# A change to a kernel

A Trainium2 kernel in Tile. Each change is traced through the code before it is run; then its result is given, and at the end why.

## The inputs

From the reference program:

~~~python
D_MODEL = 2048
BATCH = 1
SEQ = 512
DEPTH = 1
ATTN_HEAD_DIM = 64
D_ATTN = D_MODEL // 2
N_ATTN_HEADS = D_ATTN // ATTN_HEAD_DIM
ROT_DIM = ATTN_HEAD_DIM // 4
ROPE_THETA = 500000.0
DILATED_PATTERNS = ((128, 1), (512, 4), (2048, 16))
ATTN_BLOCK = 128
SSM_HEAD_DIM = 64
D_SSM = D_MODEL // 2
N_SSM_HEADS = D_SSM // SSM_HEAD_DIM
SSM_GROUPS = 4
SSM_STATE = 128
CONV_WIDTH = 4
SSD_CHUNK = 128
D_CONV = D_SSM + 2 * SSM_GROUPS * SSM_STATE
DT_MIN = 1e-3
DT_MAX = 1e-1
D_MIX = D_ATTN + D_SSM
D_IN = 3 * D_ATTN + D_SSM + D_CONV + N_SSM_HEADS
N_MEM = 256
N_CROSS_HEADS = 4
CROSS_HEAD_DIM = 128
D_CROSS = N_CROSS_HEADS * CROSS_HEAD_DIM
D_FF = 4 * D_MODEL
EPS = 1e-6
kernel_name = "hymba_ssd_dilated_attn_memxattn_sqrelu"
_drawn_inputs = setup_inputs
def setup_inputs(seed: int = 0) -> dict:
    key = jax.random.key(seed)
    ks = jax.random.split(key, 26)
    f32 = jnp.float32
    def nrm(k, shape, scale):
        return jax.random.normal(k, shape, f32) * scale
    def gain(k, shape):
        return 1.0 + 0.02 * jax.random.normal(k, shape, f32)
    dt0 = jnp.exp(jax.random.uniform(ks[9], (DEPTH, N_SSM_HEADS), f32, math.log(DT_MIN), math.log(DT_MAX)))
    return {
        "x": nrm(ks[0], (BATCH, SEQ, D_MODEL), 1.0),
        "mem": nrm(ks[1], (BATCH, N_MEM, D_MODEL), 1.0),
        "positions": jnp.broadcast_to(jnp.arange(SEQ, dtype=jnp.int32), (BATCH, SEQ)),
        "g_mix": gain(ks[2], (DEPTH, D_MODEL)),
        "w_in": nrm(ks[3], (DEPTH, D_MODEL, D_IN), D_MODEL ** -0.5),
        "g_q": gain(ks[4], (DEPTH, ATTN_HEAD_DIM)),
        "g_k": gain(ks[5], (DEPTH, ATTN_HEAD_DIM)),
        "g_attn_out": gain(ks[6], (DEPTH, D_ATTN)),
        "conv_w": nrm(ks[7], (DEPTH, CONV_WIDTH, D_CONV), CONV_WIDTH ** -0.5),
        "conv_b": nrm(ks[8], (DEPTH, D_CONV), 0.02),
        "dt_bias": dt0 + jnp.log(-jnp.expm1(-dt0)),
        "a_log": jnp.log(jax.random.uniform(ks[10], (DEPTH, N_SSM_HEADS), f32, 1.0, 16.0)),
        "d_skip": 1.0 + 0.1 * jax.random.normal(ks[11], (DEPTH, N_SSM_HEADS), f32),
        "g_ssm_out": gain(ks[12], (DEPTH, D_SSM)),
        "w_out": nrm(ks[13], (DEPTH, D_MIX, D_MODEL), D_MIX ** -0.5),
        "g_cross": gain(ks[14], (DEPTH, D_MODEL)),
        "g_mem": gain(ks[15], (DEPTH, D_MODEL)),
        "w_cq": nrm(ks[16], (DEPTH, D_MODEL, D_CROSS), D_MODEL ** -0.5),
        "w_ckv": nrm(ks[17], (DEPTH, D_MODEL, 2 * D_CROSS), D_MODEL ** -0.5),
        "g_cq": gain(ks[18], (DEPTH, CROSS_HEAD_DIM)),
        "g_ck": gain(ks[19], (DEPTH, CROSS_HEAD_DIM)),
        "w_co": nrm(ks[20], (DEPTH, D_CROSS, D_MODEL), D_CROSS ** -0.5),
        "g_mlp": gain(ks[21], (DEPTH, D_MODEL)),
        "w_up": nrm(ks[22], (DEPTH, D_MODEL, D_FF), D_MODEL ** -0.5),
        "w_down": nrm(ks[23], (DEPTH, D_FF, D_MODEL), D_FF ** -0.5),
    }
def setup_inputs(seed=0):
    import zlib
    import numpy as np
    out = dict(_drawn_inputs(seed))
    spreads = {}
    factors = {'g_q': 5.86,
     'g_k': 5.041,
     'g_attn_out': 5.111,
     'conv_b': 3.896,
     'g_ssm_out': 5.409,
     'g_cross': 8.0,
     'g_mem': 8.0,
     'g_cq': 8.0,
     'g_ck': 8.0,
     'g_mlp': 10.027}
    for name, (base, spread) in spreads.items():
        noise = np.random.default_rng([zlib.crc32(name.encode()), seed]).standard_normal(out[name].shape)
        drawn = base * np.exp(spread * noise) if base else spread * noise
        out[name] = jnp.asarray(drawn.astype(out[name].dtype))
    for name, factor in factors.items():
        out[name] = (out[name] * factor).astype(out[name].dtype)
    return out
~~~

## The kernel

This version passes the check below. Parts that the changes do not touch are left out, as marked.

~~~python
from contextlib import ExitStack
import numpy as np
import concourse.bass as bass
import concourse.tile as tile
from concourse import mybir
from concourse._compat import with_exitstack
F32 = mybir.dt.float32
F32R = mybir.dt.float32r
I32 = mybir.dt.int32
AF = mybir.ActivationFunctionType
OP = mybir.AluOpType
AX = mybir.AxisListType
S = 512
D = 2048
NT = 4
NK = 16
# ... lines 17 to 22 stand in the diff
C_COL, C_ID, C_TRI, C_FREQ, C_SEL, C_ROW, C_MASK = 0, 192, 320, 448, 456, 472, 640
C_COLS = 1152
COL_VECTORS = (("g_mix", 16), ("g_cross", 16), ("g_mem", 16), ("g_mlp", 16), ("g_attn_out", 8), ("g_ssm_out", 8),
               ("g_cq", 1), ("g_ck", 1), ("conv_b", 16))
def pack_vectors(inputs):
# ... lines 28 to 30 left out
    for name, n in COL_VECTORS:
        c[:, o:o + n] = inputs[name][0].reshape(n, 128).T
        o += n
    for w in range(4):
        c[:, o:o + 16] = inputs["conv_w"][0, w].reshape(16, 128).T
        o += 16
    c[:, o:o + 8] = np.repeat(inputs["d_skip"][0].reshape(8, 2).T, 64, axis=0)
# ... lines 38 to 52 left out
def pack_rows(w, n):
    k, m = w.shape
    return np.ascontiguousarray(w.reshape(k // 256, 2, 128, m // n, n).transpose(3, 0, 2, 1, 4))
# ... lines 56 to 58 left out
def pack_up(w):
    k, m = w.shape
    t = w.reshape(k // 512, 2, 2, 128, m // 256, 2, 128).transpose(4, 0, 3, 5, 2, 1, 6)
    return np.ascontiguousarray(np.stack([t[:, :, :, 1, 0], t[:, :, :, 0, 0], t[:, :, :, 0, 1], t[:, :, :, 1, 1]], axis=3))
def pack(inputs):
    w = inputs["w_in"][0]
    v = np.concatenate([w[:, 2048:3072], w[:, 6144:6160]], axis=1)
    return {
        "vec": pack_vectors(inputs),
        "x": np.ascontiguousarray(inputs["x"][0]),
        "xT": np.ascontiguousarray(inputs["x"][0].T),
        "memT": np.ascontiguousarray(inputs["mem"][0].T.reshape(8, 2, 128, 256).transpose(0, 2, 1, 3)),
        "pos": np.ascontiguousarray(inputs["positions"][0].reshape(4, 128).T),
        "wqk": pack_rows(w[:, :2048], 512),
        "wv0": pack_rows(v[:, :320], 320),
        "wv1": pack_rows(v[:, 320:640], 320),
        "wv2": pack_rows(v[:, 640:], 400),
        "wzx": pack_cols(w[:, 3072:6144]),
        "wout": pack_rows(inputs["w_out"][0], 512),
        "wcq": pack_rows(inputs["w_cq"][0], 512),
# ... lines 79 to 89 stand in the diff
    cp = ctx.enter_context(tc.tile_pool(name="cp", bufs=1))
    wp = ctx.enter_context(tc.tile_pool(name="wp", bufs=2))
    dp = ctx.enter_context(tc.tile_pool(name="dp", bufs=1, space=bass.MemoryType.DRAM))
    sp = ctx.enter_context(tc.tile_pool(name="sp", bufs=4))
    pp = ctx.enter_context(tc.tile_pool(name="pp", bufs=8, space=bass.MemoryType.PSUM))
    bp = ctx.enter_context(tc.tile_pool(name="bp", bufs=NBUF))
    mixer = ExitStack()
    bq = mixer.enter_context(tc.tile_pool(name="bq", bufs=NBUFQ))
    def big(dtype=F32):
        return bp.tile([128, 512], dtype, name="b", tag="b")
    def scratch():
        return bq.tile([128, 512], F32, name="q", tag="q")
    def small(w, name="s"):
        return sp.tile([128, w], F32, name=name, tag=f"s{w}", bufs=4 if w > 32 else 12)
    def bank(tag="aux"):
        return pp.tile([128, 512], F32, name=tag, tag=tag, bufs=MMB if tag == "mm" else 8 - MMB)
    def h3(ap, a):
        return ap.rearrange("p (a b) -> p a b", a=a)
    act.preload_act_table_set("natural_log_exp_and_others")
    cst = cp.tile([128, C_COLS], F32, name="cst")
    nc.sync.dma_start(cst[:, :C_ID], vec[:, :C_ID])
    ident = cst[:, C_ID:C_ID + 128]
    nmask = cst[:, C_MASK:C_MASK + 512]
    tri = cst[:, C_TRI:C_TRI + 128]
    ones = cp.tile([128, 128], F32, name="ones")
    nc.gpsimd.memset(ones, 1.0)
    for _ in range(WARM):
        pe.matmul(bank()[:, :128], ones, ones, start=True, stop=True)
# ... lines 118 to 124 left out
    c_attn, c_ssm, c_ck, c_cb, dsk = (cols[n] for n in ("g_attn_out", "g_ssm_out", "g_ck", "conv_b", "d_skip"))
    c_cw = [cols[f"w{i}"] for i in range(4)]
    gq_b, gk_b = cst[:, C_ROW:C_ROW + 64], cst[:, C_ROW + 64:C_ROW + 128]
# ... lines 128 to 136 left out
        dve.scalar_tensor_tensor(dst, t, 1.5, y, op0=OP.add, op1=OP.mult)
    def rsqrt_bank(ps, n):
        v, y, t = big(), big(), big()
        dve.tensor_scalar(v, ps, 1.0 / n, EPS, op0=OP.mult, op1=OP.add)
        act.activation(y, v, AF.Ln)
        act.activation(y, y, AF.Exp, scale=-0.5)
        act.activation(t, y, AF.Square)
        dve.scalar_tensor_tensor(t, t, -0.5, v, op0=OP.mult, op1=OP.mult)
        dve.scalar_tensor_tensor(y, t, 1.5, y, op0=OP.add, op1=OP.mult)
        return y
    def split(src, w=512):
        hi, lo = big(F32R), big(F32R)
        act.activation(hi[:, :w], src, AF.Copy)
        dve.tensor_tensor(lo[:, :w], src, hi[:, :w].bitcast(F32), OP.subtract)
        return hi, lo
    def split_scaled(ps, col, w=512):
        hi, lo = big(F32R), big(F32R)
        act.activation(hi[:, :w], ps, AF.Copy, scale=col)
        dve.scalar_tensor_tensor(lo[:, :w], ps, col, hi[:, :w].bitcast(F32), op0=OP.mult, op1=OP.subtract)
        return hi, lo
    def load(src):
        a, n = src.shape[1], src.shape[2]
        raw = wp.tile([128, 1024], F32, name="wr", tag="wr", bufs=WR)[:, :a * n]
        nc.sync.dma_start(h3(raw, a), src)
        return raw, a, a * n
    def weights(src):
        with tc.high_priority(PRI):
            raw, a, n = src if isinstance(src, tuple) else load(src)
            hi = wp.tile([128, 1024], F32R, name="wh", tag="wh", bufs=WH)[:, :n]
            lo = wp.tile([128, 1024], F32R, name="wl", tag="wl", bufs=WH)[:, :n]
            act.activation(hi, raw, AF.Copy)
            dve.tensor_tensor(lo, raw, hi.bitcast(F32), OP.subtract)
        return h3(hi, a), h3(lo, a)
    def mm3(ps, l, r, start, stop):
# ... lines 171 to 179 stand in the diff
            ahd = ahead[k // 2] if k // 2 < len(ahead) else w[k // 2]
# ... lines 181 to 191 stand in the diff
        nk = len(acts)
        for k in range(0, nk, 8):
            wh, wl = weights(w[k // 8])
            for kk in range(8):
                mm3(ps, (wh[:, kk, :], wl[:, kk, :]), acts[k + kk], k + kk == 0, k + kk == nk - 1)
        return ps
    def transposes(dst, srcs):
        for i, src in enumerate(srcs):
            pe.transpose(dst[:, i * 128:i * 128 + src.shape[0]], src, ident)
    def token_sums(sq, nt):
        p, s = bank(), small(nt, "ts")
        for t in range(nt):
            pe.matmul(p[:, t:t + 1], sq[:, t * 128:t * 128 + 128], onec, start=True, stop=True)
        dve.tensor_copy(s, p[:, :nt])
        return s
    xt_raw, ahead, ahead_1 = [], [], []
# ... lines 208 to 223 stand in the diff
    rb = cp.tile([128, 512], F32, name="rb")
    def split_h(i):
        if i == 0:
            hi = wp.tile([128, 1024], F32R, name="wh", tag="wh", bufs=WH)
            lo = wp.tile([128, 1024], F32R, name="wl", tag="wl", bufs=WH)
            ahead[0] = h3(hi, 2), h3(lo, 2)
        for d in range(2 * i, 2 * i + 2):
            hT.append(split_scaled(xt_raw[d], c_mix[:, d:d + 1]))
            if i == 0:
                w = slice(d * 512, d * 512 + 512)
                act.activation(hi[:, w], first[:, w], AF.Copy)
                dve.tensor_tensor(lo[:, w], first[:, w], hi[:, w].bitcast(F32), OP.subtract)
    sel = cp.tile([32, 16], F32R, name="sel")
    def first_chunk(i):
        for d in range(2 * i, 2 * i + 2):
            act.activation(xt_raw[d], xt_raw[d], AF.Square)
# ... lines 240 to 262 left out
    def ts(out_, in_, a, b=None, op0=OP.mult, op1=OP.add):
# ... lines 264 to 274 left out
    for e in (24, 17, 10):
# ... lines 276 to 279 left out
        r_ += [ts(jk, ang, 2.0 ** -e, MAGIC), ts(jk, jk, MAGIC, op0=OP.subtract), stt(ang, jk, -(2.0 ** e), ang),
               ts(red, jk, m_hi) if e == 24 else stt(red, jk, m_hi, red), stt(red, jk, m_lo, red)]
    r_ += [tt(ang, ang, red, OP.add), ts(jk, ang, 1.0 / TWO_PI, MAGIC), ts(jk, jk, MAGIC, op0=OP.subtract)]
    p1 = 6.28125
    p2 = float(np.round((TWO_PI - p1) * 2.0 ** 21) / 2.0 ** 21)
    p3 = float(TWO_PI - p1 - p2)
    r_ += [stt(ang, jk, -pc, ang) for pc in (p1, p2, p3)]
    r_ += [ts(ang, ang, 0.25), tt(zz, ang, ang), ts(sn, zz, 1.0 / 362880.0)]
    r_ += [stt(sn, sn, cf, zz, OP.add, OP.mult) for cf in (-1.0 / 5040.0, 1.0 / 120.0, -1.0 / 6.0)]
    r_ += [stt(sn, sn, 1.0, ang, OP.add, OP.mult), ts(cs, zz, -1.0 / 3628800.0)]
    r_ += [stt(cs, cs, cf, zz, OP.add, OP.mult) for cf in (1.0 / 40320.0, -1.0 / 720.0, 1.0 / 24.0, -0.5)]
    r_ += [ts(cs, cs, 1.0, op0=OP.add)]
    for _ in range(2):
        r_ += [tt(zz, sn, sn), stt(sn, sn, 2.0, cs, OP.mult, OP.mult), ts(cs, zz, -2.0, 1.0)]
    r_ += [cpy(rope_c[:, :, i, :], h3(cs, 4)) for i in range(2)]
# ... lines 295 to 301 stand in the diff
            with tc.manual_schedule():
                ps = gemm_rows(hT, wqk[0], ahead=ahead, hooks=(split_h, first_chunk))
            token_norm()
        sq = small(32, "sqh")
        qn = []
        for t in range(NT):
            q, b = big(), big()
            qn.append(q)
            act.activation(q, ps[t], AF.Copy)
            act.activation(b, q, AF.Square)
            dve.tensor_reduce(sq[:, t * 8:t * 8 + 8], h3(b, 8), AX.X, OP.add)
        rs = small(32, "rs")
        rxb = rx[:, :, None].to_broadcast([128, 4, 8])
        dve.tensor_tensor(h3(sq, 4), h3(sq, 4), rx2[:, :, None].to_broadcast([128, 4, 8]), OP.mult)
        rsqrt(rs, sq, 64)
        dve.tensor_tensor(h3(rs, 4), h3(rs, 4), rxb, OP.mult)
        for t in range(NT):
            q3 = h3(qn[t], 8)
            dve.tensor_tensor(q3, q3, rs[:, t * 8:t * 8 + 8, None].to_broadcast([128, 8, 64]), OP.mult)
            dve.tensor_tensor(q3, q3, g_b[:, None, :].to_broadcast([128, 8, 64]), OP.mult)
            q4 = q3[:, :, 0:16].rearrange("p h (a b) -> p h a b", a=2)
            ta, tb = small(128, "ta"), small(128, "tb")
            ta4 = ta.rearrange("p (h a b) -> p h a b", h=8, a=2)
            tb4 = tb.rearrange("p (h a b) -> p h a b", h=8, a=2)
            dve.tensor_tensor(ta4, q4, rope_c[:, t, None, :, :].to_broadcast([128, 8, 2, 8]), OP.mult)
            for i in range(2):
# ... lines 328 to 333 stand in the diff
            o = big()
# ... lines 335 to 348 stand in the diff
            if h0 == 10:
                dve.scalar_tensor_tensor(dtr[:, t, :], ps[t][:, 384:400], rx[:, t:t + 1], dtb, op0=OP.mult, op1=OP.add)
            for h in range(nh):
                V[t, h0 + h] = b[:, h * 64:h * 64 + 64]
    dt = cp.tile([128, 4, 16], F32, name="dt")
    dtf, dtrf = dt.rearrange("p a b -> p (a b)"), dtr.rearrange("p a b -> p (a b)")
    u, s1, z1, p1t = small(64, "u"), small(64, "s1"), small(64, "z1"), small(64, "p1")
    act.activation(u, dtrf, AF.Abs)
    act.activation(u, u, AF.Exp, scale=-1.0)
    dve.tensor_scalar(z1, u, 2.0, None, op0=OP.add)
# ... lines 359 to 362 left out
    for kk in (17, 15, 13, 11, 9, 7, 5, 3):
        dve.scalar_tensor_tensor(p1t, p1t, 1.0 / kk, z1, op0=OP.add, op1=OP.mult)
    dve.scalar_tensor_tensor(p1t, p1t, 1.0, s1, op0=OP.add, op1=OP.mult)
# ... lines 366 to 374 left out
    p = bank()
# ... lines 376 to 378 left out
    dve.tensor_tensor(ddtf, p[:, 64:128], acsf, OP.subtract)
# ... lines 380 to 385 left out
    act.activation(a2r, acs, AF.Copy)
    dve.tensor_copy(a2[:, :, 0:16], a2r.bitcast(F32))
    dve.tensor_tensor(a2[:, :, 16:32], acs, a2r.bitcast(F32), OP.subtract)
    p = bank()
    for t in range(NT):
        pe.transpose(p[0:32, t * 128:t * 128 + 128], a2[:, t, :], ident)
    act.activation(acsT, p[0:32, :], AF.Copy)
    O = []
    def attention(j):
        PT = {}
        for a in range(2):
            hs = slice(64 * a, 64 * a + 64)
            nmx, den = small(4, "nmx"), small(4, "den")
            P = []
            for t in range(NT):
                n = (t + 1) * 128
                s = bank()
                pe.matmul(s[:, :n], qT[j][hs, t * 128:t * 128 + 128], kT[j][hs, :n], start=True, stop=True)
                b = big()
                P.append(b)
                dve.tensor_tensor_reduce(b[:, :n], s[:, :n], nmask[:, 512 - n:512], 1.0, 3e38, OP.add, OP.min,
                                         nmx[:, t:t + 1])
                act.activation(b[:, :n], b[:, :n], AF.Exp, scale=-1.0, bias=nmx[:, t:t + 1],
                               accum_out=den[:, t:t + 1])
            rd = small(4, "rd")
            dve.reciprocal(rd, den)
            for t in range(NT):
                n = (t + 1) * 128
                dve.tensor_scalar(P[t][:, :n], P[t][:, :n], rd[:, t:t + 1], None, op0=OP.mult)
            for grp in ((0,), (1, 3), (2,)):
                p, o = bank(), 0
                b = big()
                for kb in grp:
                    PT[a, kb] = b[:, o:o + 512 - kb * 128]
                    for t in range(kb, NT):
                        pe.transpose(p[:, o:o + 128], P[t][:, kb * 128:kb * 128 + 128], ident)
# ... lines 422 to 440 left out
    def conv(ps, ci):
        b, r_ = big(), big()
        dve.tensor_tensor(r_, ps, rb, OP.mult)
        act.activation(b, r_, AF.Identity, bias=c_cb[:, ci:ci + 1], scale=c_cw[3][:, ci:ci + 1])
        for s in range(1, 4):
            dve.scalar_tensor_tensor(b[:, s:], r_[:, :512 - s], c_cw[3 - s][:, ci:ci + 1], b[:, s:],
                                     op0=OP.mult, op1=OP.add)
# ... lines 448 to 451 left out
    for j in range(8):
        attention(j)
        g = j // 2
        if j % 2 == 0:
# ... lines 456 to 461 stand in the diff
        BS[g] = big()
        act.activation(BS[g][:, :384], p[:, :384], AF.Copy)
        p = bank()
        for c in range(4):
            cs_ = slice(c * 128, c * 128 + 128)
            pe.matmul(p[:, cs_], BT[g][:, cs_], CT[g][:, cs_], start=True, stop=True)
        CB[g] = big()
        dve.tensor_tensor(h3(CB[g], 4), h3(p, 4), tri[:, None, :].to_broadcast([128, 4, 128]), OP.mult)
    def norm_cols(tiles, cols_, n):
        acc = None
        for b in tiles:
            q = big()
            act.activation(q, b, AF.Square)
            if acc is None:
                acc = q
            else:
                dve.tensor_tensor(acc, acc, q, OP.add)
        p = bank()
        pe.matmul(p, ones, acc, start=True, stop=True)
        r = rsqrt_bank(p, n)
# ... lines 482 to 487 stand in the diff
        zt = big()
        dve.tensor_tensor(zt, zp, rb, OP.mult)
        e = silu_gate(zt)
        dve.tensor_tensor(zt, zt, e, OP.mult)
        p = bank()
        transposes(p, [xt[:, c * 128:c * 128 + 128] for c in range(4)])
        xd, xdd = scratch(), scratch()
# ... lines 495 to 499 left out
        st = bank()
        for c in range(3):
            cs_ = slice(c * 128, c * 128 + 128)
            pe.matmul(st[:, cs_], BS[g][:, cs_], xdd[:, cs_], start=True, stop=True)
        H = scratch()
# ... lines 505 to 530 left out
        for c in range(4):
# ... lines 532 to 535 left out
            for a in range(2):
                o = c * 128 + a * 64
                if c:
                    pe.matmul(y[64 * a:64 * a + 64, cs_], H[:, o - 128:o - 64], Ce[a][:, cs_], start=False, stop=True)
        dve.scalar_tensor_tensor(xt, xt, dsk[:, j:j + 1], y, op0=OP.mult, op1=OP.add)
        dve.tensor_tensor(xt, xt, zt, OP.mult)
        return xt
    Y = []
    prev = None
    for j in range(9):
        if j < 8:
            xt = conv(gemm_cols(hT, wzx[8 + j]), j)
            zp = gemm_cols(hT, wzx[j])
        if prev:
            Y.append(ssd(j - 1, *prev))
            if j % 2 == 0:
# ... lines 552 to 557 stand in the diff
    ss2 = cp.tile([128, 16], F32, name="ss2")
    ss3 = cp.tile([128, 16], F32, name="ss3")
    x2d = dp.tile([4, 4, 128, 512], F32, name="x2d")
    x3d = dp.tile([4, 4, 128, 512], F32, name="x3d")
    def residual(b, ps, t, n, ss_, dst):
        q = big()
        dve.tensor_tensor(b, b, ps, OP.add)
        act.activation(q, b, AF.Square, accum_out=ss_[:, 4 * t + n:4 * t + n + 1])
        act.dma_start(dst[t, n], b)
    cat += [split(b) for b in Y]
    x2T = []
    for n in range(4):
        xr = []
        for t in range(NT):
            xr.append(big())
            nc.sync.dma_start(xr[t], x[t * 128:t * 128 + 128, n * 512:n * 512 + 512])
        ps = gemm_rows(cat, wout[n])
        for t in range(NT):
            residual(xr[t], ps[t], t, n, ss2, x2d)
        for i in range(4):
# ... lines 578 to 583 stand in the diff
        rsqrt(r, s4, D)
        dve.tensor_scalar(v, s4, 1.0 / D, EPS, op0=OP.mult, op1=OP.add)
        return r, v
    def split_to(hi, lo, src):
        act.activation(hi, src, AF.Copy)
        dve.tensor_tensor(lo, src, hi.bitcast(F32), OP.subtract)
    H0, H1 = slice(0, 256), slice(256, 512)
    order = [wcq[0, 0]]
    for k in range(8):
        order += [wcq[0, k + 1] if k < 7 else wckv[0, 0], wco[k // 2, k % 2]]
    order += [wckv[0, k] for k in range(1, 8)] + [wckv[1, k] for k in range(8)]
    raws, wts, cow = [], [], []
    def fetch():
        if len(raws) < len(order):
            raws.append(load(order[len(raws)]))
    def take():
        p = len(wts) + len(cow) // 2
        if p == len(order):
            return
        if p % 2 or p > 16 or p == 0:
            wts.append(weights(raws[p]))
        else:
            cow.extend(split(raws[p][0][:, i * 512:i * 512 + 512]) for i in range(2))
# ... lines 607 to 617 stand in the diff
    r2, v2 = row_rstd(ss2)
    memT, msq = [], []
    def mem_unit(k):
        b = big()
        nc.gpsimd.dma_start(h3(b, 2), memT_d[k])
        mh, ml = big(F32R), big(F32R)
        for i, m in enumerate((H0, H1)):
            g = c_mem[:, 2 * k + i:2 * k + i + 1]
            act.activation(mh[:, m], b[:, m], AF.Copy, scale=g)
            dve.scalar_tensor_tensor(ml[:, m], b[:, m], g, mh[:, m].bitcast(F32), op0=OP.mult, op1=OP.subtract)
            memT.append((mh[:, m], ml[:, m]))
        act.activation(b, b, AF.Square)
        if k:
            dve.tensor_tensor(msq[0], msq[0], b, OP.add)
        else:
            msq.append(b)
# ... lines 634 to 663 left out
    P, qcT, kcT = {}, [], []
# ... lines 665 to 671 left out
        dve.tensor_reduce(nm, h3(s, 2), AX.X, OP.max, negate=True)
# ... lines 673 to 684 left out
    def probs_T(h):
        pt = []
        for m in range(2):
# ... lines 688 to 690 left out
            if m:
                act.activation(b, p, AF.Copy)
            else:
                dve.tensor_copy(b, p)
            pt.append(b)
        return pt
    def weighted(h, pt, vc):
        p = bank("mm")
        for m in range(2):
            pe.matmul(p, vc[m][:, h * 128:h * 128 + 128], pt[m], start=m == 0, stop=m == 1)
        return split(p)
    XF = []
    def forms_T(n, xr):
        for j in range(4):
            p = bank("aux" if n % 2 else "mm")
            transposes(p, [xr[t][:, j * 128:j * 128 + 128] for t in range(NT)])
# ... lines 707 to 718 stand in the diff
            hl_ = split(src)
            out_ += [tuple(a[:, H] for a in hl_) for H in (H0, H1)]
        XF.append(out_)
    def load_rows(n):
        xr = []
        for t in range(NT):
            xr.append(big())
            nc.gpsimd.dma_start(xr[t], x2d[t, n])
        return xr
    def third_out(n, xr, ps):
        xs = []
        for t in range(NT):
            dve.tensor_tensor(xr[t], xr[t], ps[t], OP.add)
# ... lines 732 to 737 stand in the diff
        for t in range(NT):
# ... lines 739 to 750 stand in the diff
        shi = wq.tile([128, 1024], F32R, name="sh", tag="sh")
        act.activation(hi[:, :768], raw[:, 256:], AF.Copy)
        s1, s2, s3, s4 = (sw[:, 256 * i:256 * i + 256] for i in range(4))
        dve.tensor_tensor(s1, w21, w22, OP.add)
        dve.tensor_tensor(s2, s1, w11, OP.subtract)
        dve.tensor_tensor(s3, w11, w21, OP.subtract)
        dve.tensor_tensor(s4, w12, s2, OP.subtract)
        act.activation(shi, sw, AF.Copy)
        lo = wp.tile([128, 1024], F32R, name="wl", tag="wl", bufs=WH)
        slo = wq.tile([128, 1024], F32R, name="sl", tag="sl")
        dve.tensor_tensor(lo[:, :768], raw[:, 256:], hi[:, :768].bitcast(F32), OP.subtract)
        dve.tensor_tensor(slo, sw, shi.bitcast(F32), OP.subtract)
        wf = [tuple(h3(a[:, 256 * i:256 * i + 256], 2) for a in (hi, lo)) for i in range(3)]
# ... lines 764 to 788 stand in the diff
    c2 = cp.tile([128, 4], F32, name="c2")
    uw, uf = [], []
    with tc.manual_schedule():
        ps = [bank("mm") for _ in range(NT)]
        for k in range(8):
# ... lines 794 to 797 left out
        psk = [bank() for _ in range(2)]
        for k in range(8):
            take()
            if k == 0:
                dve.tensor_tensor(msq[0][:, H0], msq[0][:, H0], msq[0][:, H1], OP.add)
# ... lines 803 to 816 left out
        for k in range(8):
# ... lines 818 to 821 left out
            if k == 1:
                head_scale(kc, head_rstd(sq), range(2))
                xr = [load_rows(0)]
# ... lines 825 to 846 left out
        for n in range(4):
# ... lines 848 to 853 left out
            if n:
                xc = list(forms_T(n - 1, xs))
                hl = big(F32R), big(F32R)
# ... lines 857 to 871 left out
        for d in range(2):
            up_products(pu, 0, d, uf[0])
        uf.append(up_forms(uw[2]))
        xc = list(forms_T(3, xs))
        hl = big(F32R), big(F32R)
        forms(xc[0], xc[1], hl, H0)
        third_sums(3, xr[3])
        for d in range(2):
            up_products(pu, 1, d, uf[1])
        uf.append(up_forms(uw[3]))
        forms(xc[2], xc[3], hl, H1)
        for q in (2, 3):
            for d in range(2):
                up_products(pu, q, d, uf[q])
    up_out(0, pu)
# ... lines 887 to 931 stand in the diff
    nc = _bacc.Bacc("TRN2", target_bir_lowering=False, num_devices=1)
    arrays, args = {}, []
    packed = pack({k: np.asarray(v) for k, v in inputs.items()})
    for name in _ARRAYS:
        a = packed[name]
        arrays[f"in_{name}_dram"] = a
        args.append(nc.dram_tensor(f"in_{name}_dram", a.shape, mybir.dt.from_np(a.dtype), kind="ExternalInput").ap())
    args.append(nc.dram_tensor("out_0_dram", (1, S, D), F32, kind="ExternalOutput").ap())
    with tile.TileContext(nc) as tc:
        tile_layer(tc, *args)
    r = _run(nc, [arrays], core_ids=[0])
    return r.results[0]["out_0_dram"]
~~~

## The check

Each version is built for the chip and then run in the instruction-level simulator with its race detector on. The run must end, and the outputs must be finite and agree with the reference within bounds. A version can fail by a data race, a semaphore race, a deadlock, NaN or inf, wrong values, a read of memory that it has not written, or a refusal by the build. The simulator fills memory that was never written with NaN and refuses most reads of bytes that still belong to an earlier tile. Tile gives a tile its slot at its first write; tiles of one tag take their slots in the order in which the code first writes them, while other ready work may be reordered; a deadlock over slots is found when the kernel is built. The race detector takes semaphore waits and drains, with what follows from them, as order. Queue order serves between TensorE's matmuls and transposes, except in the row-tile case below; on another engine it does not order a compute instruction's write after an earlier compute instruction's read, whatever the distance. It also counts as data races, when nothing orders them, two engines on one PSUM bank and 32-partition quadrant, reads included; two matmuls from different row tiles of one tiling mode into one bank and quadrant; and two Pool instructions in which different Q7 cores both read or both write the same 16 partitions, the cores being counted from each operand's start partition. A wait on an engine's compute instruction covers its earlier compute instructions. Most reads of SBUF or PSUM bytes last written under another tensor's name are refused, padding included.

## Change 1, to the kernel above

~~~diff
--- before.py
+++ after.py
@@ -17,6 +17,7 @@
 NH = 16
 FF = 8192
 FCH = 1024
+DS = 1024
 EPS = 1e-6
 MAGIC = 12582912.0
 TWO_PI = 2.0 * np.pi
@@ -79,11 +80,12 @@
         "wckv": pack_rows(inputs["w_ckv"][0], 512),
         "wco": pack_rows(inputs["w_co"][0], 512),
         "wup": pack_up(inputs["w_up"][0]),
-        "wdown": pack_rows(inputs["w_down"][0], 512),
+        "wds": pack_up(inputs["w_down"][0][:, :DS]),
+        "wdp": pack_rows(inputs["w_down"][0][:, DS:], 512),
     }
 @with_exitstack
-def tile_layer(ctx, tc, vec, x, xT, memT_d, pos, wqk, wv0, wv1, wv2, wzx, wout, wcq, wckv, wco, wup, wdown,
-               out):
+def tile_layer(ctx, tc, vec, x, xT, memT_d, pos, wqk, wv0, wv1, wv2, wzx, wout, wcq, wckv, wco, wup, wds, wdp,
+               out, dump=None):
     nc = tc.nc
     act, dve, pe = nc.scalar, nc.vector, nc.tensor
     out = out[0]
@@ -171,9 +173,11 @@
         pe.matmul(ps, l[0], r[0], start=start, stop=False)
         pe.matmul(ps, l[0], r[1], start=False, stop=False)
         pe.matmul(ps, l[1], r[0], start=False, stop=stop)
-    def gemm_rows(acts, w, nt=NT, ahead=(), hooks=None):
+    def tile_order(nt, last):
+        return [(kk, t) for t in range(nt) for kk in range(2)] if last else [(kk, t) for kk in range(2) for t in range(nt)]
+    def gemm_rows(acts, w, nt=NT, ahead=(), hooks=None, banks=None):
         n, nk = w.shape[3], 2 * w.shape[0]
-        ps = [bank("mm") for _ in range(nt)]
+        ps = banks or [bank("mm") for _ in range(nt)]
         for k in range(0, nk, 2):
             if hooks:
                 hooks[0](k // 2)
@@ -181,11 +185,10 @@
             wh, wl = ahd if isinstance(ahd, tuple) and len(ahd) == 2 else weights(ahd)
             if hooks:
                 hooks[1](k // 2)
-            for kk in range(2):
-                for t in range(nt):
-                    ts = slice(t * 128, t * 128 + 128)
-                    mm3(ps[t][:, :n], (acts[k + kk][0][:, ts], acts[k + kk][1][:, ts]),
-                        (wh[:, kk, :], wl[:, kk, :]), k + kk == 0, k + kk == nk - 1)
+            for kk, t in tile_order(nt, k == nk - 2):
+                ts = slice(t * 128, t * 128 + 128)
+                mm3(ps[t][:, :n], (acts[k + kk][0][:, ts], acts[k + kk][1][:, ts]),
+                    (wh[:, kk, :], wl[:, kk, :]), k + kk == 0, k + kk == nk - 1)
         return ps
     def gemm_cols(acts, w):
         ps = bank("mm")
@@ -208,16 +211,17 @@
     pos_i = cp.tile([128, 4], I32, name="pos_i")
     first = wp.tile([128, 1024], F32, name="wr", tag="wr", bufs=WR)
     ahead.append((first, 2, 1024))
-    for d in range(NK):
-        xt_raw.append(big())
-        nc.sync.dma_start(xt_raw[d], xT[d * 128:d * 128 + 128, :])
-        if d < 2:
-            nc.sync.dma_start(first[:, d * 512:d * 512 + 512], wqk[0, 0, :, d])
-        elif d in (3, 5, 10, 13):
-            ahead.append(load(wqk[0, len(ahead)]))
-        if d == 3:
-            nc.sync.dma_start(pos_i, pos)
-            nc.sync.dma_start(cst[:, C_ID:], vec[:, C_ID:])
+    with tc.manual_schedule():
+        for d in range(NK):
+            xt_raw.append(big())
+            nc.sync.dma_start(xt_raw[d], xT[d * 128:d * 128 + 128, :])
+            if d < 2:
+                nc.sync.dma_start(first[:, d * 512:d * 512 + 512], wqk[0, 0, :, d])
+            elif d in (3, 5, 10, 13):
+                ahead.append(load(wqk[0, len(ahead)]))
+            if d == 3:
+                nc.sync.dma_start(pos_i, pos)
+                nc.sync.dma_start(cst[:, C_ID:], vec[:, C_ID:])
     hT = []
     rx = cp.tile([128, 4], F32, name="rx")
     rx2 = cp.tile([128, 4], F32, name="rx2")
@@ -295,7 +299,7 @@
     r_ += [ts(rope_s[:, :, 0, :], h3(sn, 4), -1.0), cpy(rope_s[:, :, 1, :], h3(sn, 4))]
     n_ = -(-len(r_) // 6)
     rope_steps = [[], *(r_[i * n_:(i + 1) * n_] for i in range(6)), []]
-    def qk_chunk(i, g_b, dst):
+    def qk_chunk(i, g_b):
         if i:
             ps = gemm_rows(hT, wqk[i], ahead=ahead_1 if i == 1 else ())
         else:
@@ -328,6 +332,8 @@
                 dve.tensor_tensor(tb4[:, :, i, :], q4[:, :, 1 - i, :],
                                   rope_s[:, t, None, i, :].to_broadcast([128, 8, 8]), OP.mult)
             dve.tensor_tensor(q4, ta4, tb4, OP.add)
+        return qn
+    def qk_T(qn, dst):
         for j in range(4):
             p = bank()
             transposes(p, [qn[t][:, j * 128:j * 128 + 128] for t in range(NT)])
@@ -335,14 +341,18 @@
             act.activation(o, p, AF.Copy)
             dst.append(o)
     qT, kT = [], []
-    qk_chunk(0, gq_b, qT)
-    qk_chunk(1, gq_b, qT)
-    qk_chunk(2, gk_b, kT)
-    qk_chunk(3, gk_b, kT)
+    qn_ = None
+    for i in range(4):
+        qn = qk_chunk(i, gq_b if i < 2 else gk_b)
+        if i:
+            qk_T(qn_, qT if i < 3 else kT)
+        qn_ = qn
     V = {}
     dtr = cp.tile([128, 4, 16], F32, name="dtr")
     for h0, nh, w in ((0, 5, wv0), (5, 5, wv1), (10, 6, wv2)):
         ps = gemm_rows(hT, w[0])
+        if h0 == 5:
+            qk_T(qn_, kT)
         for t in range(NT):
             b = big()
             act.activation(b[:, :nh * 64], ps[t][:, :nh * 64], AF.Copy, scale=rx[:, t:t + 1])
@@ -456,6 +466,7 @@
             BT[g] = conv(gemm_cols(hT, wzx[16 + g]), 8 + g)
         else:
             CT[g] = conv(gemm_cols(hT, wzx[20 + g]), 12 + g)
+    if dump: dump("O", O)
     for g in range(4):
         p = bank()
         transposes(p, [BT[g][:, c * 128:c * 128 + 128] for c in range(3)])
@@ -482,6 +493,7 @@
         for i, b in enumerate(tiles):
             dve.scalar_tensor_tensor(b, b, cols_[:, i:i + 1], r, op0=OP.mult, op1=OP.mult)
     norm_cols(O, c_attn, 1024)
+    if dump: dump("On", O)
     cat = [split(b) for b in O]
     def ssd(j, xt, zp):
         g = j // 2
@@ -552,6 +564,7 @@
                 g = (j - 1) // 2
                 norm_cols(Y[2 * g:2 * g + 2], c_ssm[:, 2 * g:2 * g + 2], 256)
         prev = (xt, zp)
+    if dump: dump("Yn", Y)
     mixer.close()
     wq = ctx.enter_context(tc.tile_pool(name="wq", bufs=WQ, reuse_waits="tile"))
     xres = {}
@@ -578,6 +591,7 @@
             p = bank()
             transposes(p, [xr[t][:, i * 128:i * 128 + 128] for t in range(NT)])
             x2T.append(split_scaled(p, c_cross[:, 4 * n + i:4 * n + i + 1]))
+        if dump: dump("x2_%d" % n, xr)
     def row_rstd(ss_):
         s4, r, v = small(4, "s4"), cp.tile([128, 4], F32, name="rr", tag="rr", bufs=2), cp.tile([128, 4], F32, name="rv", tag="rv", bufs=2)
         dve.tensor_reduce(s4, h3(ss_, 4), AX.X, OP.add)
@@ -607,11 +621,10 @@
         fetch()
     def mms(ps, acts, i, k, nk):
         wh, wl = wts[i]
-        for kk in range(2):
-            for t in range(len(ps)):
-                ts = slice(t * 128, t * 128 + 128)
-                mm3(ps[t], (acts[2 * k + kk][0][:, ts], acts[2 * k + kk][1][:, ts]), (wh[:, kk, :], wl[:, kk, :]),
-                    k + kk == 0, 2 * k + kk == 2 * nk - 1)
+        for kk, t in tile_order(len(ps), k == nk - 1):
+            ts = slice(t * 128, t * 128 + 128)
+            mm3(ps[t], (acts[2 * k + kk][0][:, ts], acts[2 * k + kk][1][:, ts]), (wh[:, kk, :], wl[:, kk, :]),
+                k + kk == 0, 2 * k + kk == 2 * nk - 1)
     for _ in range(3):
         fetch()
     take()
@@ -707,12 +720,15 @@
             xc = big()
             act.activation(xc, p, AF.Copy, scale=c_mlp[:, 4 * n + j:4 * n + j + 1])
             yield xc
-    def forms(xa, xb, hl, half):
+    def sums(xa, xb):
         f1, f2 = big(), big()
         dve.tensor_tensor(f1[:, H0], xa[:, H1], xa[:, H0], OP.subtract)
         dve.tensor_tensor(f1[:, H1], xb[:, H1], f1[:, H0], OP.subtract)
         dve.tensor_tensor(f2[:, H0], xb[:, H1], xa[:, H1], OP.subtract)
         dve.tensor_tensor(f2[:, H1], xb[:, H0], f1[:, H1], OP.subtract)
+        return f1, f2
+    def forms(xa, xb, hl, half):
+        f1, f2 = sums(xa, xb)
         out_ = [tuple(a[:, half] for a in hl)]
         split_to(*out_[0], xa[:, H0])
         for src in (xb, f1, f2):
@@ -732,6 +748,7 @@
             xs.append(big())
             act.activation(xs[t], xr[t], AF.Copy, scale=r2[:, t:t + 1])
             act.dma_start(x3d[t, n], xr[t])
+        if dump: dump("x3_%d" % n, xr)
         return xs
     def third_sums(n, xr):
         q = big()
@@ -739,12 +756,11 @@
             act.activation(q, xr[t], AF.Square, accum_out=ss3[:, 4 * t + n:4 * t + n + 1])
     prods = ((0, 0, 0, H0), (1, 1, 0, H1), (2, 6, 1, H0), (3, 3, 1, H1), (4, 4, 2, H0), (5, 5, 2, H1), (6, 2, 3, H0))
     adr = [dp.tile([128, 512], F32, name=f"a{f}") for f in range(FF // 128)]
-    def up_weights(f, q):
+    def up_weights(f, q, w=wup):
         raw = wp.tile([128, 1024], F32, name="wr", tag="wr", bufs=WR)
-        nc.sync.dma_start(raw, wup[f, q].rearrange("p a b c -> p (a b c)"))
-        return f, q, raw
-    def up_forms(w):
-        f, q, raw = w
+        nc.sync.dma_start(raw, w[f, q].rearrange("p a b c -> p (a b c)"))
+        return raw
+    def up_forms(raw):
         w21, w11, w12, w22 = (raw[:, 256 * i:256 * i + 256] for i in range(4))
         hi = wp.tile([128, 1024], F32R, name="wh", tag="wh", bufs=WH)
         sw = wq.tile([128, 1024], F32, name="sw", tag="sw")
@@ -764,25 +780,30 @@
         return wf + [tuple(h3(a[:, 256 * i:256 * i + 256], 2) for a in (shi, slo)) for i in range(4)]
     def up_bank(f):
         return [bank("aux" if f % 2 else "mm") for _ in range(4)]
-    def up_products(ps, q, d, wf):
+    def up_products(ps, q, d, wf, forms_=None, nq=4):
         for wi, xi, b, H in prods:
-            w, xf = wf[wi], XF[2 * q + d][xi]
-            st, sp_ = q == 0 and d == 0 and H is H0, q == 3 and d == 1
+            w, xf = wf[wi], (forms_ or XF)[2 * q + d][xi]
+            st, sp_ = q == 0 and d == 0 and H is H0, q == nq - 1 and d == 1
             pe.matmul(ps[b][:, H], w[0][:, d], xf[0], start=st, stop=False, skip_group_check=True)
             pe.matmul(ps[b][:, H], w[0][:, d], xf[1], start=False, stop=False, skip_group_check=True)
             pe.matmul(ps[b][:, H], w[1][:, d], xf[0], start=False, stop=sp_, skip_group_check=True)
-    def up_out(f, ps):
-        p1, p2, p4, p5, p6, p7, p3 = (ps[b][:, H] for _, _, b, H in prods)
-        s, u, oa, ob = big(), big(), big(), big()
-        act.activation(s[:, H0], p1, AF.Copy)
-        dve.tensor_tensor(oa[:, H0], p2, s[:, H0], OP.add)
-        dve.tensor_tensor(u[:, H0], p6, s[:, H0], OP.add)
+    def combine(banks, copy):
+        p1, p2, p4, p5, p6, p7, p3 = (banks[b][:, H] for _, _, b, H in prods)
+        u, oa, ob = big(), big(), big()
+        if copy:
+            s = big()
+            act.activation(s[:, H0], p1, AF.Copy)
+            p1 = s[:, H0]
+        dve.tensor_tensor(oa[:, H0], p2, p1, OP.add)
+        dve.tensor_tensor(u[:, H0], p6, p1, OP.add)
         dve.tensor_tensor(u[:, H1], p7, u[:, H0], OP.add)
-        dve.tensor_tensor(s[:, H1], p5, u[:, H0], OP.add)
+        dve.tensor_tensor(u[:, H0], p5, u[:, H0], OP.add)
         dve.tensor_tensor(ob[:, H1], p5, u[:, H1], OP.add)
         dve.tensor_tensor(ob[:, H0], p4, u[:, H1], OP.add)
-        dve.tensor_tensor(oa[:, H1], p3, s[:, H1], OP.add)
-        for i, o in enumerate((oa, ob)):
+        dve.tensor_tensor(oa[:, H1], p3, u[:, H0], OP.add)
+        return oa, ob
+    def up_out(f, ps):
+        for i, o in enumerate(combine(ps, True)):
             act.activation(o, o, AF.Relu)
             act.activation(o, o, AF.Square)
             act.dma_start(adr[2 * f + i], o)
@@ -887,45 +908,134 @@
     r3, _ = row_rstd(ss3)
     dve.tensor_tensor(c2, r3, r3, OP.mult)
     dve.tensor_tensor(c2, c2, v2, OP.mult)
-    for f in range(1, FF // 256):
+    LAST = FF // 256 - 1
+    for f in range(1, LAST):
         ps = up_bank(f)
         for q in range(4):
             wf = up_forms(up_weights(f, q))
             for d in range(2):
                 up_products(ps, q, d, wf)
         up_out(f, ps)
-    acc = {}
-    for f in range(FF // FCH):
-        aT = []
-        for i in range(FCH // 128):
-            H = slice(i % 2 * 512, i % 2 * 512 + 512)
-            if f or i >= 4:
-                b, hi, lo = big(), big(F32R), big(F32R)
+    NC, NP = FF // FCH, FCH // 256
+    steps = [("U", 0, LAST, q, 4) for q in range(4)]
+    for c in range(NC):
+        for g in ("P0", "S0", "S1", "P1", "S2", "S3") if c < NC - 1 else ("P0", "S0", "S1", "S2", "S3", "P1"):
+            n = 4 if g[0] == "P" else FCH // 512
+            steps += [(g[0], c, int(g[1]), q, n) for q in range(n)]
+    raws, wts, banks, acc, accs = {}, {}, {}, {}, {}
+    araw, aT, AF_ = {}, {}, {}
+    tags = [1]
+    def load_step(i):
+        if i < len(steps):
+            kind, c, j, q, n = steps[i]
+            if kind == "P":
+                raws[i] = load(wdp[j, c * n + q])
             else:
-                if i % 2 == 0:
-                    wide = [wq.tile([128, 1024], dt_, name=n, tag=n) for n, dt_ in (("sw", F32), ("sh", F32R), ("sl", F32R))]
-                b, hi, lo = (w[:, H] for w in wide)
-            nc.sync.dma_start(b, adr[f * FCH // 128 + i])
-            split_to(hi, lo, b)
-            aT.append((hi, lo))
-        for n in range(4):
-            if f == 0:
+                raws[i] = up_weights(j, c * n + q, wup if kind == "U" else wds)
+    def prep_step(i):
+        if i < len(steps):
+            wts[i] = weights(raws.pop(i)) if steps[i][0] == "P" else up_forms(raws.pop(i))
+    def mm_step(i):
+        kind, c, j, q, n = steps[i]
+        if q == 0:
+            tags[0] += 1
+            banks[kind, c, j] = [bank("mm" if tags[0] % 2 else "aux") for _ in range(4)]
+        ps, w = banks[kind, c, j], wts.pop(i)
+        if kind == "P":
+            if c == 0 and q == 0:
                 for t in range(NT):
-                    acc[t, n] = big()
-                    nc.sync.dma_start(acc[t, n], x3d[t, n])
-            ps = gemm_rows(aT, wdown[n, f * FCH // 256:(f + 1) * FCH // 256])
+                    acc[t, j] = big()
+                    nc.sync.dma_start(acc[t, j], x3d[t, j + DS // 512])
+            for kk, t in tile_order(NT, q == n - 1):
+                ts = slice(t * 128, t * 128 + 128)
+                mm3(ps[t], tuple(a[:, ts] for a in aT[c, q][kk]), (w[0][:, kk, :], w[1][:, kk, :]),
+                    q + kk == 0, q == n - 1 and kk == 1)
+        else:
+            for d in range(2):
+                up_products(ps, q, d, w, None if kind == "U" else [AF_[c, k] for k in range(NP)], n)
+    def evac_step(i):
+        kind, c, j, q, n = steps[i]
+        if i < 0 or q < n - 1:
+            return
+        ps = banks.pop((kind, c, j))
+        if kind == "U":
+            up_out(j, ps)
+        elif kind == "P":
             for t in range(NT):
-                dve.scalar_tensor_tensor(acc[t, n], ps[t], c2[:, t:t + 1], acc[t, n], op0=OP.mult, op1=OP.add)
-                if f == FF // FCH - 1:
-                    nc.sync.dma_start(out[t * 128:t * 128 + 128, n * 512:n * 512 + 512], acc[t, n])
+                dve.scalar_tensor_tensor(acc[t, j], ps[t], c2[:, t:t + 1], acc[t, j], op0=OP.mult, op1=OP.add)
+                if c == NC - 1:
+                    o = DS + j * 512
+                    nc.sync.dma_start(out[t * 128:t * 128 + 128, o:o + 512], acc[t, j])
+        else:
+            if c == 0:
+                accs[j] = [big() for _ in range(3)]
+                accs[j].append(big() if j % 2 == 0 else accs[j - 1][3][:, H1])
+            for b in range(4):
+                w = slice(0, 512 if b < 3 else 256)
+                if c:
+                    dve.tensor_tensor(accs[j][b][:, w], ps[b][:, w], accs[j][b][:, w], OP.add)
+                else:
+                    act.activation(accs[j][b][:, w], ps[b][:, w], AF.Copy)
+    def a_load(c, p):
+        araw[c, p] = [big(), big()]
+        for k in range(2):
+            nc.sync.dma_start(araw[c, p][k], adr[c * FCH // 128 + 2 * p + k])
+    def a_split(c, p):
+        aT[c, p] = [split(b) for b in araw[c, p]]
+    def a_forms(c, p):
+        hl = aT[c, p] + [split(f) for f in sums(*araw.pop((c, p)))]
+        fs = [tuple(a[:, H] for a in p_) for p_ in hl for H in (H0, H1)]
+        AF_[c, p] = fs[:1] + fs[2:]
+    o2s = {}
+    def cols_sum(j):
+        o2s[j] = combine(accs[j], False)
+    def cols_out(j):
+        o2 = o2s[j]
+        for tp in range(2):
+            p, r = bank("mm" if tags[0] % 2 == 0 else "aux"), big()
+            for i in range(2):
+                t, h = 2 * tp + i, slice(256 * i, 256 * i + 256)
+                nc.sync.dma_start(r[:, h], x3d[t, j // 2, :, j % 2 * 256:j % 2 * 256 + 256])
+                for k in range(2):
+                    pe.transpose(p[:, 256 * i + 128 * k:256 * i + 128 * k + 128], o2[k][:, t * 128:t * 128 + 128], ident)
+                dve.scalar_tensor_tensor(r[:, h], p[:, h], c2[:, t:t + 1], r[:, h], op0=OP.mult, op1=OP.add)
+                nc.sync.dma_start(out[t * 128:t * 128 + 128, j * 256:j * 256 + 256], r[:, h])
+    tasks = {}
+    for c in range(NC):
+        b = 4 + 16 * c
+        for at, fn, p in ((-8, a_load, 0), (-8, a_load, 1), (-7, a_split, 0), (-7, a_forms, 0), (-6, a_split, 1),
+                          (-6, a_forms, 1), (0, a_load, 2), (0, a_load, 3), (1, a_split, 2), (1, a_forms, 2),
+                          (2, a_split, 3), (2, a_forms, 3)) if c else (
+                         (-3, a_load, 0), (-3, a_load, 1), (-2, a_split, 0), (-1, a_load, 2), (-1, a_split, 1), (-1, a_forms, 0),
+                         (0, a_load, 3), (0, a_split, 2), (1, a_split, 3), (1, a_forms, 1), (2, a_forms, 2), (3, a_forms, 3)):
+            tasks.setdefault(b + at, []).append((fn, c, p))
+    for at, fn, j in ((0, cols_sum, 0), (0, cols_sum, 1), (1, cols_sum, 2), (1, cols_out, 0), (2, cols_out, 1),
+                      (2, cols_sum, 3), (3, cols_out, 2), (3, cols_out, 3)):
+        tasks.setdefault(len(steps) - 4 + at, []).append((fn, j))
+    def run_steps(a, b):
+        for i in range(a, b):
+            load_step(i + 2)
+            prep_step(i + 1)
+            for t in tasks.get(i, ()):
+                t[0](*t[1:])
+            evac_step(i - 1)
+            mm_step(i)
+    load_step(0)
+    load_step(1)
+    prep_step(0)
+    with tc.manual_schedule():
+        run_steps(0, MAN)
+    run_steps(MAN, len(steps))
+    evac_step(len(steps) - 1)
 NBUF = 68
 NBUFQ = 12
 WR, WH, WQ = 3, 2, 2
 MMB = 4
 WARM = 12
+MAN = 0
 PRI = 100
 _ARRAYS = ("vec", "x", "xT", "memT", "pos", "wqk", "wv0", "wv1", "wv2", "wzx", "wout", "wcq", "wckv", "wco",
-           "wup", "wdown")
+           "wup", "wds", "wdp")
 def kernel(**inputs):
     import concourse.bacc as _bacc
     from concourse.bass_utils import run_bass_kernel_spmd as _run
~~~

### Trace

1. The diff in order:
- Host: `DS = 1024`. `wdown` becomes `wds` (`pack_up`, columns 0–1023) and `wdp` (`pack_rows`, columns 1024–2047). Signature and `_ARRAYS` follow.
- `tile_order`: in the last K pair, tokens become the outer loop (`gemm_rows`, `mms`).
- The initial sync DMAs go inside `tc.manual_schedule()`.
- `qk_chunk` returns `qn`; `qk_T` runs one chunk later, the last time in the V loop.
- `dump` hooks, default None.
- `forms` gives up `sums`; `up_weights` returns `raw`; `up_products` takes forms and `nq`; `up_out` goes through `combine`.
- The tail becomes 132 steps with bank groups, accumulators `acc` and `accs`, and tasks.

2. Packing. `pack_up` on [8192,1024] gives (4,16,128,4,2,128). `up_weights(j, c*n+q, wds)` has n=2, so block 2c+q runs 0..15 and j 0..3. The row is 512·block + 256·d + 128·half + p. `a_load` reads `adr[8c+2p+k]`, where p is the 256-row pair and k the 128-row half. `up_products` picks `forms_[2*q+d]`, which is pair 2q+d: it agrees. `wdp` is (2,32,128,2,512); `wdp[j, 4c+q]` pairs with `aT[c,q][kk]`. It agrees.

3. Are the seven forms in the old order? `fs` is [a0,a1,b0,b1,f1_0,f1_1,f2_0,f2_1]. `fs[:1] + fs[2:]` drops a1, leaving xa0, xb0, xb1, f1, f1, f2, f2: exactly what `forms` builds.

4. `combine`. Old s[H1]=p5+u0 now goes into u[H0]. u[H1]=p7+u0 is computed before that, and ob reads only u[H1] and PSUM. oa[H1]=p3+u[H0]. The values are the same. With `copy=False` all inputs lie in SBUF at start partition 0, so none has two inputs in different quadrants. With True each op has one PSUM operand, as the Trainium skill's PSUM page requires.

5. Accumulate flags. `st` is true only for the H0 product at q=0, d=0. The PSUM page says `first_mm` clears the whole bank's bits, so the H1 product that follows in bank 0 with start=False overwrites, and later ones add. Bank 3 gets H0 only, and the evacuation reads 256 columns of it. `tile_order` changes no start or stop: each token has its own bank, kk=0 precedes kk=1.

6. Steps by hand. U is 0–3. Chunk c starts at 4+16c. `evac_step(-1)` indexes `steps[-1]` and returns on i<0. Group tags: U takes tags=2, "aux". The loop's last group, f=30, took "mm" and f=31 would have been aux, so alternation holds. A group is evacuated at the first step of the next, before a third group asks for that tag. Raws: at step i, i+1 and i+2 are held, within WR=3. wh/wl: i and i+1, within WH=2; sh/sl likewise.

7. Is every form ready at Python time? c=0: splits 0,1,2,3 at steps 2,3,4,5 against uses at 4,5,6,7; forms at 3,5,6,7 against S0 at step 8, which lists all four. c=1, b=20: pairs 0 and 1 at 13 and 14, pairs 2 and 3 at 21 and 22; P0 q=2 is step 22, S0 is 24. Closed. adr[62],[63] are written by `up_out(31)` at step 4 and read at 116.

8. Slots of tag "b", 68. From c=1: acc 8, accs 4·3+2=14, chunk forms 4·8=32, total 54. At relative step 8 four raws: 58. At 9, pair 0 of the next chunk: 64 settled. At 10 `a_split` brings 68, and f1 needs a 69th. Does this deadlock? A slot opens once S3's q=0 (relative 14) has read pairs 0 and 1 for the last time. Steps 10–14 first-write only wr, wh, wl, sw, sh, sl and PSUM tiles; P1's evacuation writes existing acc. Nothing there needs f1, and `MAN = 0` leaves the steps to the scheduler, which may pass blocked work. It is a stall, not a cycle. Chunk 0 has fewer accs: 8+7+32+16=63, and S2's four make 67. S3's accs come after chunk 0's pairs are freed.

9. U phase: XF holds 56 tiles, 14 freed per U step; raws and splits follow as they fall. Nothing in U needs a new tile until `up_out`. Closed.

10. Tail. Chunk 7 runs P0,S0..S3,P1; P1 is 128–131. `cols_sum(0)`,`(1)` at 128 follow S1's evacuation at 124; `cols_sum(2)` at 129 follows 126; `cols_sum(3)` at 130 follows S3's at 128. `accs[1][3]` is `accs[0][3][:, H1]`; each half is written by its own j before being read. `cols_out` takes the tag opposite to P1's, that is S3's banks, already emptied. Within one bank PE transposes half 1 while DVE reads half 0; Tile orders same-bank pairs of two engines. Columns: j//2 and j%2·256 give j·256. `x3d[t, j+2]` and DS+512j match.

11. `qk_T`: i=1 and 2 fill qT, i=3 and the V loop fill kT. Peak slots in the loop over `qk_chunk`: near 32+8+4+4+4=52. `qn` is fully written by the Copy. kT is complete before `attention`.

12. The manual block: `first` plus loads at d=3,5,10,13 are five wr tiles over three slots. The load at d=10 needs `first` released, whose readers are in `split_h(0)`, a later manual block on ACT and DVE. Could this cycle? By data, those readers need xT 0 and 1, `first` and the c_mix columns, all queued ahead on sync. The next release, `weights(ahead[1])`, needs xT 2 and 3 and wqk[0,1], also ahead. So program order per engine has no cycle. A total order across engines would, but no printed line shows one.

13. Rebinding `raws, wts` comes after the last `fetch`, `take` and `mms` calls. The argument order matches `_ARRAYS`.

14. Forecast: no certain fault appears. The riskiest points are f1's 69th slot, closed by `MAN = 0` and S3's independence of it, and the fourth wr load in the manual block, which remains the main doubt, as a build-time deadlock. A pass is expected.

Verdict before the run: it passes the check (chance of passing: 73 in 100).

### Result

The version deadlocked.

~~~text
DeadlockException: Deadlock detected!
Tile wr_140 (needed by I-141, InstDMACopy from kernel.py::162) is waiting for a slot of tag 'wr' (without tag= or offset=, a tile's tag is its name) of pool 'wp' (bufs=3); all of that tag's slots are held by wr_107, wr_120, wr_128.
If the tiles on a line above must be live at the same time, raise bufs= for their tag or give some of them another tag.
  line 1050, in kernel: with tile.TileContext(nc) as tc:
~~~

## Trying a fix

Step 12 named this doubt: `wr_140` is the load at `d == 10`; `wr_107`, `wr_120`, `wr_128` are `first` and the loads at 3 and 5, filling bufs=3. Their readers come after the new manual block, so the block must close before the fourth.

~~~diff
--- before.py
+++ after.py
@@ -212,6 +212,9 @@
     first = wp.tile([128, 1024], F32, name="wr", tag="wr", bufs=WR)
     ahead.append((first, 2, 1024))
-    with tc.manual_schedule():
+    with ExitStack() as early:
+        early.enter_context(tc.manual_schedule())
         for d in range(NK):
+            if d == 10:
+                early.close()
             xt_raw.append(big())
             nc.sync.dma_start(xt_raw[d], xT[d * 128:d * 128 + 128, :])
~~~

The fixed part now first-writes exactly three `wr` tiles against three slots. From `d == 10` the loads stand outside a manual block, as they did in the version that passed, so readers of `first` may be scheduled past them. No tile is added and space is unchanged. The remaining risk is a fault that this deadlock hid: the tail's tight count of 68 `b` slots, or the empty manual block at `MAN = 0`. Chance of passing: 77 in 100.

The patched version passed the check.

The run confirms that ending the manual block before `d == 10` cures the deadlock, with all five 'wr' tiles and `WR` kept. The message also offers raising `bufs` for the tag, so "must close" was too strong; that remedy was not tried. The tail's 68 `b` slots and the empty block at `MAN = 0` raised no second fault. It does not show whether the block could end later. The patch gives up the fixed order of the DMAs from `d == 10` on; the patched version was not run on a chip.

## Why change 1 failed

The rule that decides the case is a slot count under a held order: `bufs=WR` with `WR` 3, from the code, allows three unreleased 'wr' tiles, and a slot returns only after the tile's last reader. `tc.manual_schedule()` holds xT 11 to 15 on sync behind the load at `d == 10`, and the readers of `first` stand in the next manual block behind `split_scaled`, whose 'b' tiles come after those of `xt_raw`, since tiles of one tag take their slots in the order in which the code first writes them.

The kernel before the change filled the same five 'wr' tiles outside any manual block, so the scheduler could place the readers of `first` before the load at `d == 10`.

On a chip. The build stops while the instructions are being ordered, so no program exists and nothing reaches a chip.

The trace in hindsight. Step 12 reached the exact place, then closed with "program order per engine has no cycle". That assumed, unchecked, that ACT and DVE work written after the block could be ordered ahead of the block's remaining sync DMAs. It said that a total order would cycle and set this aside because "no printed line shows one", but did not weigh the order in which the 'b' tiles are first written.

The count of first writes against `WR` inside the block, with the readers of `first` all written after it, was enough to doubt the block. The printed `weights` shows the contrast: past the preloaded tiles, it issues each load immediately before the instructions that read it.

Step 8's 69th 'b' slot named a second possible stall. The patched version leaves the tail as it was and is built without a deadlock, so the conclusion of step 8 held. Step 14 ranked the right doubt first but forecast a pass.

To carry over. When a change wraps tile-writing code in `tc.manual_schedule()`, count the first writes of each tag inside the block, together with the tiles of that tag still held when it begins, against `bufs`. Where the count exceeds `bufs`, check that the readers which free a slot are written before the write that needs it, or that neither they nor what stands ahead of them on their engines needs anything queued behind that write, the order in which tiles of one tag are first written included.
